# A change to a kernel

A Trainium2 kernel in Tile. Each change is traced through the code before it is run; then its result is given, and at the end why.

## The inputs

From the reference program:

~~~python
D_MODEL = 2048
BATCH = 1
SEQ = 512
DEPTH = 1
DEC_BATCH = 8
DEC_SEQ = 1
PAST_LEN = 256
PAGE_SIZE = 128
M_HEADS = 4
M_DK = 128
M_DV = 256
F_HEADS = 8
F_DH = 128
D_FF = 5632
CONV_W = 3
CHUNK = 128
Q_BLOCK = 128
NORM_EPS = 1e-6
M_QK = M_HEADS * M_DK
M_V = M_HEADS * M_DV
F_W = F_HEADS * F_DH
SPLIT_SIZES = (M_QK, M_QK, M_V, M_V, M_HEADS, M_HEADS, F_W, F_W, F_W, F_HEADS, D_MODEL, D_MODEL)
SPLIT_POINTS = tuple(sum(SPLIT_SIZES[:i + 1]) for i in range(len(SPLIT_SIZES) - 1))
P_IN = sum(SPLIT_SIZES)
IDX_M_FORGET = 5
IDX_F_FORGET = 9
kernel_name = 'hybrid_mlstm_fox_convffn_adaln_step'
~~~

The reference program's inputs, by name, type and shape:

~~~text
x_prompt: float32 [1, 512, 2048]
x_sample: float32 [8, 1, 2048]
c_prompt: float32 [1, 2048]
c_sample: float32 [8, 2048]
cache_k: float32 [1, 20, 128, 8, 128]
cache_v: float32 [1, 20, 128, 8, 128]
cache_logf: float32 [1, 20, 128, 8]
page_table: int32 [8, 2]
state_C: float32 [1, 8, 4, 256, 128]
state_n: float32 [1, 8, 4, 128]
state_m: float32 [1, 8, 4]
state_conv: float32 [1, 8, 2, 5632]
w_ada: float32 [1, 2048, 12288]
b_ada: float32 [1, 12288]
norm1_w: float32 [1, 2048]
w_in: float32 [1, 2048, 10256]
b_in: float32 [1, 10256]
m_hnorm_w: float32 [1, 1024]
f_qnorm_w: float32 [1, 128]
f_knorm_w: float32 [1, 128]
w_proj_a: float32 [1, 1024, 2048]
w_proj_b: float32 [1, 1024, 2048]
w_out: float32 [1, 2048, 2048]
norm2_w: float32 [1, 2048]
w_ffn_in: float32 [1, 2048, 11264]
conv_w: float32 [1, 3, 5632]
conv_b: float32 [1, 5632]
w_ffn_out: float32 [1, 5632, 2048]
~~~

## The kernel

This version passes the check below. Parts that the changes do not touch are left out, as marked.

~~~python
from contextlib import ExitStack
import numpy as np
import concourse.bass as bass
import concourse.tile as tile
from concourse import mybir
from concourse._compat import with_exitstack
from concourse.masks import make_identity
F32 = mybir.dt.float32
F32R = mybir.dt.float32r
BF16 = mybir.dt.bfloat16
I32 = mybir.dt.int32
AF = mybir.ActivationFunctionType
# ... lines 13 to 23 left out
FH = 8
# ... lines 25 to 51 left out
def tile_hybrid_step(ctx: ExitStack, tc: tile.TileContext, I, O):
# ... lines 53 to 56 left out
    wp = ctx.enter_context(tc.tile_pool(name="wp", bufs=3))
    hp = ctx.enter_context(tc.tile_pool(name="hp", bufs=2 * KC))
    sp = ctx.enter_context(tc.tile_pool(name="sp", bufs=33))
    tp = ctx.enter_context(tc.tile_pool(name="tp", bufs=4))
    pa = ctx.enter_context(tc.tile_pool(name="pa", bufs=2, space=bass.MemoryType.PSUM))
    pm = ctx.enter_context(tc.tile_pool(name="pm", bufs=4, space=bass.MemoryType.PSUM))
# ... lines 63 to 71 left out
    def st(name, dt=F32):
        return sp.tile([P, 528], dt, tag="s", name=nm(name))
    def pt(name, dt=F32):
        return sp.tile([P, 528], dt, tag="p", name=nm(name), bufs=9)
# ... lines 76 to 78 left out
        return pm.tile([P, 512], F32, tag="mm", name=nm(name))
# ... lines 80 to 120 left out
    sel = mconst([P, FH], "sel", F32R)
    V.tensor_tensor(sel, ident[:, :FH], ident[:, 32:32 + FH], op=ALU.add)
    def raw_tile():
        return wp.tile([P, 1024], F32, tag="raw", name=nm("raw"), bufs=7)
    def wraw(src):
        raw = raw_tile()
# ... lines 127 to 129 left out
    def wtwo(raw, n=1024):
# ... lines 131 to 134 left out
    def wsplit(src, raw=None):
# ... lines 136 to 153 left out
    def dense(src, xs, name, raw=None):
# ... lines 155 to 490 left out
    raw = raws.pop(0)[0]
# ... lines 492 to 578 left out
        def put(j, f, *a):
            todo[j].append(on(f, *a))
# ... lines 581 to 711 left out
    lfg = mconst([P, NS * NPG, FH], "lfg")
# ... lines 713 to 744 left out
    lfx = mconst([FH, NS], "lfx")
# ... lines 746 to 755 left out
    def g_cumsum():
# ... lines 757 to 769 left out
        mm, m = cm[cur][:MH, :SEQ], cm[1 - cur][:MH, :SEQ]
# ... lines 771 to 777 left out
        nf = st("nf")[:FH, :SEQ]
        S.mul(nf, psf[32:40, :], -1.0)
        R["nF"] = rows_r(nf, FH)
# ... lines 781 to 798 left out
        for hh in range(MH):
# ... lines 800 to 818 left out
        hh = H.i
# ... lines 820 to 826 left out
        H.masks = nmb, dg
    def m_decay(H):
        hh = H.i
        nmb, dg = H.masks
        H.masks = None
        H.we = tiny("we")
        S.activation(H.we[:, :NB], aT[:, :, hh], AF.Exp, bias=nmb[:, SEQ - 1:SEQ])
        H.dts = []
# ... lines 835 to 862 left out
        H.pr = tiny("pr")
# ... lines 864 to 866 left out
        hh = H.i
# ... lines 868 to 870 left out
        H.ssc = ssc = tiny("ssc")
        H.sden = sden = tiny("sden")
# ... lines 873 to 899 left out
        hh = H.i
        Db, Ib = scb[:, hh, 0], scb[:, hh, 1]
        dv = tiny("dv")
        H.cq = cq = tiny("cq")
# ... lines 904 to 933 left out
        H.rd = rd = st("rd")
# ... lines 935 to 956 left out
        H.kt = st("kt")
# ... lines 958 to 966 left out
        H.kt = H.vt = None
# ... lines 968 to 970 left out
        for e in range(2):
            t = H.hm[e][:, SEQ:N]
            V.tensor_tensor(cq[:, e * NS:(e + 1) * NS], cq[:, e * NS:(e + 1) * NS], Ib, op=ALU.mult)
            V.tensor_tensor(t, H.v[e][:, SEQ:N], ssc[:, :NS], op=ALU.mult)
            V.tensor_tensor(t, t, cq[:, e * NS:(e + 1) * NS], op=ALU.add)
            V.tensor_tensor(t, t, sden[:, :NS], op=ALU.mult)
        sq = [pt("sq") for _ in range(2)]
        for e in range(2):
            S.activation(sq[e][:, :N], H.hm[e][:, :N], AF.Square)
        V.tensor_tensor(sq[0][:, :N], sq[0][:, :N], sq[1][:, :N], op=ALU.add)
        H.sq = parts_r(sq[0], V)
    def m_out(H, follows):
        between = [on(m_masks, follows), on(m_decay, follows)] if follows else ()
        r = rsqrt(sums_r(H.sq), 1.0 / 256, add=H.rd, between=between)
        H.rd = None
        for e in range(2):
            t = H.hm[e]
            V.tensor_tensor(t[:, :N], t[:, :N], r[:, :N], op=ALU.mult)
            V.scalar_tensor_tensor(t[:, :N], t[:, :N], col(C_HN + H.i * 2 + e), H.o[e][:, :N],
                                   op0=ALU.mult, op1=ALU.mult)
            ya.append(split(sp, "s", t, "ya"))
        if H.i == MH - 1:
            G.dma_start(O["ns"], nso)
    def three(ps, w, x, first, last):
        for i, (a, b) in enumerate(((w[0], x[0]), (w[0], x[1]), (w[1], x[0]))):
            T.matmul(ps, a, b, start=(first and i == 0), stop=(last and i == 2))
    pending += ada_steps(G1)
    calls[:] = 0, 1, 3
    mheads = [Head() for _ in range(MH)]
    for hh, H in enumerate(mheads):
        H.i, H.vt, H.hm, H.v, H.o = hh, [], [], [], []
        H.q = m_proj("q")
        H.k = m_proj("k")
        if hh == 0:
            bg += [on(m_masks, H), on(m_decay, H)]
        else:
            bg += [None, None]
        bg += [on(m_rows, H), None, None, None]
        for j in range(NB):
            bg += [on(m_scores, H, j), None]
        bg += [on(m_dots, H)]
        H.v = [m_proj("v"), m_proj("v")]
        bg += [None, on(m_values, H, 0), on(m_values, H, 1), on(m_states, H), None, on(m_den, H), None, on(m_bound, H),
               on(m_keys, H), None, None, None, on(m_num, H, 0), None, on(m_num, H, 1), None, on(m_state, H)]
        H.o = [m_proj("o"), m_proj("o")]
        follows = mheads[hh + 1] if hh + 1 < MH else None
        bg += [None] * 9 + [on(m_tokens, H)] + [None] * 6 + [on(m_out, H, follows)]
    H = mheads = follows = None
    dmg = dram([KC, P, N], "dmg")
    def w_gate(j, which):
        i = 1 + 24 + 24 + which * KC + j
        acc = dense(I["w_in"][i], h, "gate")
        sg = st("sgm")
        S.activation(z2(sg), acc, AF.Sigmoid, bias=col(C_BIN + i - 1))
        return sg
    assert not pending
    pending += ada_steps(SC2)
    calls[:] = 0, 1, 2
    sgs = []
    while bg:
        sgs.append(w_gate(len(sgs), 0))
    NG = len(sgs)
    hX = {n: [None] * 8 for n in range(1, 8)}
    for i in range(8):
        (ah, al), (bh, bl) = h[i], h[8 + i]
        hX[1][i], hX[2][i], hX[3][i] = (ah[:, :HN], al[:, :HN]), (bh[:, :HN], bl[:, :HN]), (bh[:, HN:N], bl[:, HN:N])
    dxf = dp.tile([16, P, 528], F32R, tag="dxf", name="dxf")
    def h_sums(i):
        u = [pt("hu") for _ in range(2)]
        for t, c in zip(u, (i, 8 + i)):
            V.tensor_tensor(t[:, :N], h[c][0][:, :N].bitcast(F32), h[c][1][:, :N].bitcast(F32), op=ALU.add)
        b11, b12, b21, b22 = (t[:, o:o + HN] for t in u for o in (0, HN))
        V.tensor_tensor(b11, b11, b12, op=ALU.subtract)
        V.tensor_tensor(b12, b22, b12, op=ALU.subtract)
        V.scalar_tensor_tensor(b22, b22, -1.0, b11, op0=ALU.mult, op1=ALU.subtract)
        V.scalar_tensor_tensor(b21, b22, -1.0, b21, op0=ALU.mult, op1=ALU.subtract)
        for n, f in ((5, b11), (6, b22), (7, b12), (4, b21)):
            t = st("hf", F32R) if n in (5, 6) else pt("hf", F32R)
            hX[n][i] = hi, lo = parts_of(t)
            S.copy(hi, f)
# ... lines 1051 to 1057 stand in the diff
        def __init__(self, gates):
            self.gates = gates
            super().__init__([I["w_in"][49 + g] for g in gates], hX, ORDER)
        def temp(self, name):
            return pt(name)
        def c11(self):
            V.tensor_tensor(self.tt[:, :HN], self.z, self.tt[:, :HN], op=ALU.add)
        def c12(self):
            V.tensor_tensor(self.tg[:, :HN], self.y, self.tg[:, :HN], op=ALU.add)
        def c22(self):
            V.tensor_tensor(self.tt[:, HN:N], self.x, self.tt[:, HN:N], op=ALU.add)
        def out(self, e):
            g = self.gates[e]
            parts = (self.tt[:, :HN], self.tg[:, :HN]) if e == 0 else (self.tg[:, HN:N], self.tt[:, HN:N])
            for z, t in enumerate(parts):
                o = slice(z * HN, (z + 1) * HN)
                if g < KC:
                    V.tensor_tensor(t, t, self.pa[e][:, o], op=ALU.mult)
                G.dma_start((dmg[g] if g < KC else dsg[g - KC])[:, o], t)
        def after(self, r):
            if r > 10:
                return
            b = [col(C_BIN + 48 + g) for g in self.gates]
            if r == 7:
                S.activation(self.tg[:, HN:N], self.x, AF.Sigmoid, bias=b[1], scale=-1.0)
                self.pa = []
                for g in self.gates:
                    self.pa.append(pt("pao") if g < KC else None)
                    if g < KC:
                        nc.sync.dma_start(self.pa[-1][:, :N], dmg[g])
            if r == 8:
                S.activation(self.tt[:, HN:N], self.tt[:, HN:N], AF.Sigmoid, bias=b[1], scale=-1.0)
                S.activation(self.tt[:, :HN], self.tt[:, :HN], AF.Sigmoid, bias=b[0])
                S.activation(self.tg[:, :HN], self.tg[:, :HN], AF.Sigmoid, bias=b[0])
            if r == 9:
                self.out(1)
            if r == 10:
                self.out(0)
                self.__dict__.clear()
    dv = dram([FH, P, N], "dv")
    class ValuePair(GatePair):
        def __init__(self, heads):
            self.heads = heads
            self.chunks = [25 + 3 * hh + 2 for hh in heads]
            Pair.__init__(self, [I["w_in"][i] for i in self.chunks], hX, ORDER)
        def out(self, e):
            hh = self.heads[e]
            parts = (self.tt[:, :HN], self.tg[:, :HN]) if e == 0 else (self.tg[:, HN:N], self.tt[:, HN:N])
            for z, t in enumerate(parts):
                o = slice(z * HN, (z + 1) * HN)
                G.dma_start(dv[hh][:, o], t)
                G.dma_start(O["vT"][:, hh, o], t)
        def after(self, r):
            if r > 10:
                return
            b = [col(C_BIN + i - 1) for i in self.chunks]
            if r == 7:
                S.activation(self.tg[:, HN:N], self.x, AF.Identity, bias=b[1], scale=-1.0)
            if r == 8:
                S.activation(self.tt[:, HN:N], self.tt[:, HN:N], AF.Identity, bias=b[1], scale=-1.0)
                S.activation(self.tt[:, :HN], self.tt[:, :HN], AF.Identity, bias=b[0])
                S.activation(self.tg[:, :HN], self.tg[:, :HN], AF.Identity, bias=b[0])
            if r == 9:
                self.out(1)
            if r == 10:
                self.out(0)
                self.__dict__.clear()
    dqk = dram([2, FH, P, N], "dqk")
    qwc = mconst([P, 1], "qwc")
    V.tensor_scalar(qwc, col(C_QN), -DK ** -0.5, None, op0=ALU.mult)
    nkw = mconst([P, 1], "nkw")
    V.tensor_scalar(nkw, col(C_KN), -1.0, None, op0=ALU.mult)
    mask_m = lt = None
    qkS = mconst([P, 2, 2, NS, 4], "qkS", tag="m2")
    qS, kS = qkS[:, 0], qkS[:, 1]
    class QueryPair(GatePair):
        def __init__(self, hh):
            self.hh = hh
            self.chunks = [25 + 3 * hh, 25 + 3 * hh + 1]
            self.sq, self.parts = {}, {}
# ... lines 1138 to 1180 left out
    def rows_load():
        root["x"], root["r"] = pt("xr"), pt("rb")
        for e in range(2):
            o = slice(e * 64, e * 64 + 64)
            Y.dma_start(root["x"][:, o].rearrange("p (h n) -> p h n", h=FH),
                              dqk[e, :, :, SEQ:N].rearrange("h p n -> p h n"))
            Y.dma_start(root["r"][:, o].rearrange("p (h n) -> p h n", h=FH),
# ... lines 1188 to 1203 left out
    def s_load(i):
# ... lines 1205 to 1208 left out
        W.k[i] = qb, kps
# ... lines 1210 to 1214 left out
    W = Pages()
    W.v, W.k = {}, {}
    sc = mconst([P, NPG, NS, FH], "sc", tag="m1")
    def s_scores(i, part):
        e, b = divmod(i, NS)
        qb, kps = W.k[i]
# ... lines 1221 to 1224 left out
        elif part == 0:
            V.tensor_tensor(kps, kps, qb[:, :512].unsqueeze(1).to_broadcast([P, NPG, 512]), op=ALU.mult)
        else:
            V.tensor_reduce(sc[:, :, b, e * 4:e * 4 + 4], kps.rearrange("p g (h d) -> p g h d", h=4),
                            axis=AX.X, op=ALU.add)
        if part == NPG - 1:
            del W.k[i]
    def run(fs):
        for f in fs:
            f()
    root = {}
    dss, drr = dram([2, FH, N], "dss"), dram([2, FH, N], "drr")
    def f_load(H):
        H.q, H.k, H.rq, H.rk, H.v = (st("fi") for _ in range(5))
        for t, src in ((H.q, dqk[0, H.i]), (H.rq, drr[0, H.i].partition_broadcast(P)), (H.k, dqk[1, H.i]),
                       (H.rk, drr[1, H.i].partition_broadcast(P)), (H.v, dv[H.i])):
            Y.dma_start(t[:, :N], src)
    def f_norm(H):
        for t, w, r in ((H.q, qwc, H.rq), (H.k, nkw, H.rk)):
            V.scalar_tensor_tensor(t[:, :N], t[:, :N], w, r[:, :N], op0=ALU.mult, op1=ALU.mult)
        H.rq = H.rk = None
    def f_keys_out(H):
        Y.dma_start(O["kT"][:, H.i, :], H.k[:, :N])
    heads = []
    for hh in range(FH):
        H = Head()
        H.i, H.p, H.pt, H.fs, H.sm, H.tp = hh, [], {}, {}, {}, {}
        heads.append(H)
    H = None
    gates = list(range(NG, KC + NB2))
    others = [GatePair(gates[2 * i:2 * i + 2]) for i in range(len(gates) // 2)]
    others[1:1] = [ValuePair((2 * i, 2 * i + 1)) for i in range(FH // 2)]
    units = []
    for hh in range(FH):
        units += [QueryPair(hh), others.pop(0)]
    units += others
    late_ada = {}
    def late_load(k):
        late_ada[k] = [wraw(I["w_ada"][k * P:(k + 1) * P, SH2 * DM + e * 1024:SH2 * DM + (e + 1) * 1024])
                       for e in range(2)]
    def late_product(k):
        if k == 0:
            late_ada["ps"] = mm_ps("adp")
        raw = late_ada.pop(k)
        ada_mm(late_ada["ps"], [(k, raw[g // 2][:, g % 2 * 512:(g % 2 + 1) * 512], k == 0, k == KC - 1)
                                for g in range(4)], False)
        if k == KC - 1:
            late_ada["sb"] = ada_out(late_ada.pop("ps"), 4)
    def late_turn():
        ada_store(SH2, late_ada.pop("sb"))
    t0, tq = 7 * (len(units) - 2), 7 * (2 * FH)
    halves = [(j, e) for j in range(NB2, KC) for e in range(2)]
    gw = {}
    def gate_load(n):
        if n < len(halves):
            j, e = halves[n]
            gw[n] = raw_tile()
            Y.dma_start(gw[n], I["w_in"][1 + 24 + 24 + KC + j][:, e * 1024:(e + 1) * 1024])
    def gate_cast(n):
        if n < len(halves):
            raw = gw[n]
            gw[n] = raw, *(wp.tile([P, 1024], F32R, tag=t, name=nm(t)) for t in ("wh", "wl"))
            S.copy(gw[n][1], raw)
    def gate_low(n):
        if n < len(halves):
            raw, wh, wl = gw[n]
            V.tensor_tensor(wl, raw, wh.bitcast(F32), op=ALU.subtract)
            gw[n] = wh, wl
    def gate_split(n):
        gate_cast(n)
        gate_low(n)
    def upper():
        ups = st("ups")
        G.memset(ups[:, :P], 1.0)
        G.affine_select(ups[:, :P], ups[:, :P], pattern=[[-1, P]], compare_op=ALU.is_gt, fill=0.0,
                        base=0, channel_multiplier=1)
        W.ups = ups
    late_steps = {7 * (KC + 2): late_turn, tq + 2: root_load, tq + 5: root_make, tq + 8: rows_load, tq + 11: rows_make,
                  tq + 15: lambda: (s_rows(0), s_rows(1)), t0 + 9: lambda: (hX.pop(5), f_load(heads[0]), upper()),
                  t0 + 8: lambda: (gate_load(0), gate_load(1)),
# ... lines 1305 to 1311 stand in the diff
    late_steps = {t: on(run, f) for t, f in late_steps.items()}
    for k in range(KC):
        late_steps.update({7 * (1 + k) + 3: on(late_load, k), 7 * (1 + k) + 6: on(late_product, k)})
    early = {}
    for j in range(KC):
        if j == KC - 3:
            early = {c: wraw(I["w_pa"][c]) for c in range(j, KC)}
        if j == KC - 2:
            units[0].load((1, 0), (1, 1))
        if j == KC - 1:
            units[0].load((0, 0), (0, 1))
        acc = dense(I["w_pa"][j], ya, "pa", raw=early.pop(j, None))
        if j == KC - 1:
            with tc.high_priority():
                units[0].ahead(-2)
                units[0].ahead(-1)
        if j < NG:
            t = sgs[j]
            V.tensor_tensor(z2(t), acc, z2(t), op=ALU.mult)
        else:
            t = pt("pao")
            S.copy(z2(t), acc)
        G.dma_start(dmg[j], t[:, :N])
        if j % 2 == 0 and j < KC - 2:
            h_sums(j // 2)
        if j == KC - 3:
            h_sums(KC // 2 - 1)
    assert not pending
    ya = sgs = t = None
    T, V, S = (Ordered(tc, e) for e in (T, V, S))
    for n in (7, 4):
        for i in range(8):
            t = st("hf", F32R)
            G.dma_start(t[:, :N], dxf[i + 8 * (n == 4)][:, :N])
            hX[n][i] = parts_of(t)
    run_pairs(units, late_steps, 0)
    hX = units = t = None
    G, Y = (Ordered(tc, e) for e in (G, Y))
    lfd = mconst([FH, NS, FH], "lfd")
    V.tensor_tensor(lfd, lfx.unsqueeze(2).to_broadcast([FH, NS, FH]),
                    ident[:FH, :FH].unsqueeze(1).to_broadcast([FH, NS, FH]), op=ALU.mult)
    lg4 = lfg.rearrange("p (b g) h -> p g b h", g=NPG)
    sbias = mconst([P, NPG, NS, FH], "sbias", tag="m0")
    def s_offsets():
        ups = W.ups
        psb = mm_ps("sbias")
        o0 = psb[:, 0:64].rearrange("p (b h) -> p b h", b=NS)
        o1 = psb[:, 64:128].rearrange("p (b h) -> p b h", b=NS)
        T.matmul(o0, ups[:, :P], lg4[:, 0], start=True, stop=False)
        T.matmul(o0, ones, lg4[:, 1], start=False, stop=False)
        T.matmul(o0, ones[:FH, :], lfd, start=False, stop=True)
        T.matmul(o1, ups[:, :P], lg4[:, 1], start=True, stop=False)
        T.matmul(o1, ones[:FH, :], lfd, start=False, stop=True)
        W.ps = psb
        W.ups = None
    def s_keep():
        V.tensor_copy(sbias, W.ps[:, :128].rearrange("p (g b h) -> p g b h", g=NPG, b=NS))
        W.ps = None
    vS = mconst([P, FH, NS], "vS")
    Y.dma_start(vS, dv[:, :, SEQ:N].rearrange("h p n -> p h n"))
    yf = []
    def highs(src, name, n):
        hi, lo = st(name + "h", F32R), st(name + "l", F32R)
        S.copy(hi[:, :n], src[:, :n])
        return hi, lo
    def lows(parts, src, n):
        hi, lo = parts
        V.tensor_tensor(lo[:, :n], src[:, :n], hi[:, :n].bitcast(F32), op=ALU.subtract)
    def f_split(H):
        H.qr, H.kr = highs(H.q, "fq", SEQ), highs(H.k, "fk", SEQ)
    def f_split_low(H):
        lows(H.qr, H.q, SEQ)
        lows(H.kr, H.k, SEQ)
    def f_values(H):
        H.ps = ps = mm_ps("vtp")
        for j in range(NB):
            T.transpose(ps[:, j * P:(j + 1) * P], H.v[:, j * P:(j + 1) * P], ident)
        H.vt = highs(ps, "fv", 3 * P)
        H.last = st("last")
        S.copy(H.last[:, :P], ps[:, 3 * P:])
        H.v = None
    def f_values_low(H):
        lows(H.vt, H.ps, 3 * P)
        H.ps = None
    def f_forget(H):
        psb = spread(R["nF"], H.i, "nFb")
        H.nf = st("nfb")
# ... lines 1399 to 1405 left out
            three(ps[:, :n], [t[:, i * P:n] for t in H.qr], [t[:, :n] for t in H.kr], True, False)
        T.matmul(ps[:, i * P:n], identb, mask_f, start=False, stop=True)
        H.fs[i] = ps
    def f_max(H, i):
        n = (i + 1) * P
        ps = H.fs.pop(i)
        s = st("fs")
        sm = tiny("sm")
        V.tensor_tensor_reduce(s[:, :n], ps[:, :n], H.nf[:, :n], -1.0, 3e38, ALU.add, ALU.min, sm[:, 0:1])
        S.activation(s[:, :n], s[:, :n], AF.Exp, bias=sm[:, 0:1], scale=-1.0, accum_out=sm[:, 1:2])
        H.p.append(s)
        H.sm[i] = sm
        if i == NB - 1:
            H.q = H.k = H.v = H.qr = H.kr = H.nf = None
    def f_scale(H, i):
        n = (i + 1) * P
        s, sm = H.p[i], H.sm.pop(i)
        V.reciprocal(sm[:, 1:2], sm[:, 1:2])
        V.tensor_scalar(s[:, :n], s[:, :n], sm[:, 1:2], None, op0=ALU.mult)
    def f_turn(H, j):
        w = SEQ - j * P
        ps = mm_ps("fPT")
        for b, c in ((j, 0),) if j != 1 else ((1, 0), (3, w)):
            for i in range(b, NB):
                T.transpose(ps[:, c + (i - b) * P:c + (i - b + 1) * P], H.p[i][:, b * P:(b + 1) * P], ident)
        H.pt[j] = highs(ps, "fp", w)
        H.tp[j] = ps
        if j == 1:
            S.copy(H.last[:, P:2 * P], ps[:, w:w + P])
    def f_turn_low(H, j):
        lows(H.pt[j], H.tp.pop(j), SEQ - j * P)
    def f_attend(H, j):
        if j == 0:
            H.y = mm_ps("fy")
        o = slice(j * P, (j + 1) * P)
        if j < NB - 1:
            three(H.y[:, j * P:], [t[:, o] for t in H.vt], [t[:, :SEQ - j * P] for t in H.pt.pop(j)], j == 0, False)
            H.p = None
            return
        T.matmul(H.y[:, j * P:], H.last[:, :P], H.last[:, P:2 * P], start=False, stop=True)
    def f_result(H):
        yf.append(st("yf"))
        S.copy(yf[-1][:, :SEQ], H.y)
        H.vt = H.last = H.y = None
    pp = st("pp")
    yS = mconst([P, NS, FH], "yS")
    def s_bias():
        V.tensor_tensor(sc, sc, sbias, op=ALU.add)
    def s_turn():
        pqk = pt("pqk")[:, :64]
        V.tensor_tensor(pqk.rearrange("p (b e h) -> p e b h", b=NS, e=2), qS, kS, op=ALU.mult)
        W.ps = ps = mm_ps("sS")
        for g in range(NPG):
            T.transpose(ps[:64, g * P:(g + 1) * P], sc[:, g].rearrange("p b h -> p (b h)"), ident)
        T.matmul(ps[:64, 256:257], pqk, ones[:, 0:1], start=True, stop=True)
    def s_max():
        ps = W.ps
        W.sm = sm = tiny("smx")
        V.tensor_reduce(sm[:64, 0:1], ps[:64, :257], axis=AX.X, op=ALU.max)
        V.tensor_scalar(sm[:64, 0:1], sm[:64, 0:1], -1.0, None, op0=ALU.mult)
        S.activation(pp[:64, :257], ps[:64, :257], AF.Exp, bias=sm[:64, 0:1], accum_out=sm[:64, 1:2])
        W.ps = None
    def s_scale():
        sm = W.sm
        V.reciprocal(sm[:64, 1:2], sm[:64, 1:2])
        V.tensor_scalar(pp[:64, :257], pp[:64, :257], sm[:64, 1:2], None, op0=ALU.mult)
        W.sm = None
    def s_weights():
        W.ps = ps = mm_ps("sPT")
        for g in range(NPG):
            T.transpose(ps[:, g * 64:(g + 1) * 64], pp[:64, g * P:(g + 1) * P], ident[:64, :64])
        T.matmul(ps[:, 128:192], pp[:64, 256:257].to_broadcast([64, P]), ident[:64, :64], start=True, stop=True)
        G.memset(pp[:, :512], 0.0)
    def s_places():
        ps = W.ps
        V.tensor_tensor(yS, ps[:, 128:192].rearrange("p (b h) -> p b h", b=NS),
                         vS.rearrange("p h b -> p b h"), op=ALU.mult)
        pz = pp[:, :512].rearrange("p (g b i) -> p g b i", g=NPG, b=NS)
        V.tensor_copy(pz[:, :, :, :FH], ps[:, :128].rearrange("p (g b h) -> p g b h", g=NPG, b=NS))
        W.pz = pz
# ... lines 1486 to 1492 stand in the diff
        if g == 0:
            W.o = mm_ps("sO")
        for b4 in range(4):
            T.matmul(W.o[32 * b4:32 * b4 + 32, :], W.pz[:, g, n // 4 * 4 + b4, :], W.v.pop(n * 4 + b4)[:, :512],
                     start=(g == 0), stop=(g == NPG - 1), tile_position=(0, 32 * b4))
    def s_copy():
        W.ob = pt("ob")
        S.copy(W.ob[:, :512], W.o)
    def s_heads(i):
        W.ps = ps = mm_ps("sOT")
        for h4 in range(4):
            T.transpose(ps[:, h4 * P:(h4 + 1) * P], W.ob[:, h4 * P:(h4 + 1) * P], ident)
    def s_add(i):
        bg4, e = divmod(i, 2)
        ps = W.ps
        W.ps = None
        for h4 in range(4):
            hh = e * 4 + h4
            V.tensor_tensor(yS[:, bg4 * 4:bg4 * 4 + 4, hh], yS[:, bg4 * 4:bg4 * 4 + 4, hh],
                            ps[:, h4 * P:(h4 + 1) * P].rearrange("p (b i) -> p b i", b=4)[:, :, hh], op=ALU.add)
    plan = {}
    def put(s, f, *a):
        plan.setdefault(s, []).append(on(f, *a))
    def y_split(hh):
        yf[hh] = highs(yf[hh], "yf", SEQ), yf[hh]
    def y_low(hh):
        yf[hh], src = yf[hh]
        lows(yf[hh], src, SEQ)
    def y_sample(hh):
# ... lines 1522 to 1532 stand in the diff
        put(b + 2, f_split, H)
        put(b + 3, f_values, H)
        put(b + 4, f_split_low, H)
        put(b + 5, f_values_low, H)
        for s, i in ((8, 0), (9, 1), (11, 2), (12, 3)):
            put(b + s, f_scores, H, i)
            put(b + s + 1, f_max, H, i)
            put(b + s + 3, f_scale, H, i)
        for j in range(3):
            put(b + 19 + j, f_turn, H, j)
            put(b + 21 + j, f_turn_low, H, j)
# ... lines 1544 to 1578 stand in the diff
        mg[j] = st("sgm")
        nc.sync.dma_start(mg[j][:, :N], dsg[j])
    def gate_out(j, acc):
        t = st("sgm")
        S.activation(z2(t), acc, AF.Identity, bias=col(C_BIN + 48 + KC + j))
        done.append(lambda: Y.dma_start(dsg[j], t[:, :N]))
    done = []
    for n, (j, e) in enumerate(halves):
        if e == 0:
            acc = acc_ps("gate")
        wh, wl = gw.pop(n)
        for k in range(8):
            xh, xl = h[8 * e + k]
            o = slice(k * P, (k + 1) * P)
            for i, (a, b) in enumerate(((wh, xh), (wh, xl), (wl, xh))):
                for z in range(2):
                    T.matmul(acc[:, z, :HN], a[:, o], b[:, z * HN:(z + 1) * HN],
                             start=(e == 0 and k == 0 and i == 0), stop=(e == 1 and k == 7 and i == 2))
            if k in (1, 4) and done:
                done.pop(0)()
            if k == 2:
                gate_cast(n + 2)
            if k == 4:
                gate_low(n + 2)
            if k == 3:
                gate_load(n + 4)
            run(plan.pop(8 * n + k, ()))
        if e == 1:
            done.append(on(gate_out, j, acc[:, :, :HN]))
    while done:
        done.pop(0)()
    assert not plan, plan
    acc = wh = wl = gw = None
    T, V, S, G, Y = nc.tensor, nc.vector, nc.scalar, nc.gpsimd, nc.sync
    order = [j for i in range(8) for j in (i, 8 + i)]
    for j in order[:4]:
        fetch_gate(j)
    h = None
    mX = {n: [None] * 8 for n in range(1, 8)}
    def hl_parts(pool, tag, src, n=N):
        hi, lo = (pool.tile([P, 528], F32R, tag=tag, name=nm("mf")) for _ in range(2))
        S.copy(hi[:, :n], src[:, :n])
        V.tensor_tensor(lo[:, :n], src[:, :n], hi[:, :n].bitcast(F32), op=ALU.subtract)
        return [(hi[:, o:o + HN], lo[:, o:o + HN]) for o in (0, HN)]
    def m_first(i):
        a = mg[i]
        hi, lo = mX[1][i] = parts_of(st("mf", F32R))
        S.copy(hi, a[:, :HN])
        V.tensor_tensor(lo, a[:, :HN], hi.bitcast(F32), op=ALU.subtract)
    def m_second(i):
        mX[2][i], mX[3][i] = hl_parts(hp, "hl", mg[8 + i])
    def quarters(i):
        return [t[:, o:o + HN] for t in (mg[i], mg[8 + i]) for o in (0, HN)]
    def m_sums(i, part):
        b11, b12, b21, b22 = quarters(i)
        if part == 0:
            V.tensor_tensor(b11, b11, b12, op=ALU.subtract)
            V.tensor_tensor(b12, b22, b12, op=ALU.subtract)
        if part == 1:
            V.scalar_tensor_tensor(b22, b22, -1.0, b11, op0=ALU.mult, op1=ALU.subtract)
        if part == 2:
            V.scalar_tensor_tensor(b21, b22, -1.0, b21, op0=ALU.mult, op1=ALU.subtract)
    def m_parts(i, n):
        if n == 5:
            mX[5][i], mX[7][i] = hl_parts(hp, "hl", mg[i])
            return
        f = quarters(i)[3 if n == 6 else 2]
        t = (st if i == 7 else pt)("mf", F32R)
        hi, lo = mX[n][i] = parts_of(t)
        S.copy(hi, f)
        V.tensor_tensor(lo, f, hi.bitcast(F32), op=ALU.subtract)
        if i < 7:
            G.dma_start(dxf[i + 8 * (n == 4)][:, :N], t[:, :N])
    def m_forms(i):
        m_sums(i, 0)
        m_second(i)
        m_sums(i, 1)
        m_parts(i, 5)
        m_sums(i, 2)
        m_parts(i, 6)
# ... lines 1659 to 1749 left out
    for n, j in enumerate(order):
# ... lines 1751 to 1768 left out
        if j >= NB2:
# ... lines 1770 to 1807 left out
        raw = raws.pop((u, o, e))
# ... lines 1809 to 1811 left out
        wh, wl, raw = w
        V.tensor_tensor(wl, raw, wh.bitcast(F32), op=ALU.subtract)
# ... lines 1814 to 1874 left out
        at = st("at")
# ... lines 1876 to 1897 left out
    def beside(some, e, z, ks=range(8)):
# ... lines 1899 to 1916 left out
        at = part[f]
# ... lines 1918 to 1953 left out
    casts, some = [], []
# ... lines 1955 to 1961 left out
    some = [(0, 0, ws[0]), (0, 1, ws[1])]
# ... lines 1963 to 1975 left out
    ws, some = [], []
# ... lines 1977 to 1986 left out
    some = None
# ... lines 1988 to 2105 left out
        raw, b4 = {}, []
# ... lines 2107 to 2233 left out
_OUTS = {
    "yT": [P, KC, N], "kT": [P, FH, N], "vT": [P, FH, N], "lf": [FH, N],
# ... lines 2236 to 2238 left out
def _pack(inp):
# ... lines 2240 to 2260 left out
    for h in range(FH):
# ... lines 2262 to 2278 left out
    d["cache_logf"] = a["cache_logf"].reshape(-1, FH)
# ... lines 2280 to 2308 left out
    I = {k: nc.dram_tensor("in_" + k, v.shape, mybir.dt.from_np(v.dtype), kind="ExternalInput").ap()
         for k, v in arrays.items()}
# ... lines 2311 to 2315 left out
~~~

## The check

Each version is built for the chip and then run in the instruction-level simulator with its race detector on. The run must end, and the outputs must be finite and agree with the reference within bounds. A version can fail by a data race, a semaphore race, a deadlock, NaN or inf, wrong values, a read of memory that it has not written, or a refusal by the build. The simulator fills memory that was never written with NaN and refuses most reads of bytes that still belong to an earlier tile. Tile gives a tile its slot at its first write; tiles of one tag take their slots in the order in which the code first writes them, while other ready work may be reordered; a deadlock over slots is found when the kernel is built. The race detector takes semaphore waits and drains, with what follows from them, as order. Queue order serves between TensorE's matmuls and transposes, except in the row-tile case below; on another engine it does not order a compute instruction's write after an earlier compute instruction's read, whatever the distance. It also counts as data races, when nothing orders them, two engines on one PSUM bank and 32-partition quadrant, reads included; two matmuls from different row tiles of one tiling mode into one bank and quadrant; and two Pool instructions in which different Q7 cores both read or both write the same 16 partitions, the cores being counted from each operand's start partition. A wait on an engine's compute instruction covers its earlier compute instructions. Most reads of SBUF or PSUM bytes last written under another tensor's name are refused, padding included.

## Change 1, to the kernel above

~~~diff
--- before.py
+++ after.py
@@ -1051,7 +1051,7 @@
             V.tensor_tensor(lo, f, hi.bitcast(F32), op=ALU.subtract)
             if n in (7, 4):
                 G.dma_start(dxf[i + 8 * (n == 4)][:, :N], t[:, :N])
-    NB2 = 6
+    NB2 = 8
     assert (NG + NB2) % 2 == 0
     dsg = dram([KC, P, N], "dsg")
     class GatePair(Pair):
@@ -1305,7 +1305,7 @@
                   t0 + 10: lambda: (gate_load(2), gate_load(3)), t0 + 12: on(s_load, 4),
                   t0 + 11: on(gate_split, 0), t0 + 13: lambda: (gate_split(1), f_norm(heads[0]))}
     late_steps = {t: [f] for t, f in late_steps.items()}
-    pages = ((133, 142), (138, 147), (143, 152), (148, 156))
+    pages = ((133, 143), (140, 150), (147, 157), (152, 162))
     for i, (a, b) in enumerate(pages):
         for t, f in ((a, on(s_load, i)), (b, on(s_scores, i, 0)), (b + 2, on(s_scores, i, 1))):
             late_steps.setdefault(t, []).append(f)
@@ -1486,7 +1486,7 @@
         W.ps = None
     def s_gather(i):
         e, g, b = i // 8 % 2, i // 4 % 2, i // 16 * 4 + i % 4
-        W.v[i] = (pt if i // 4 % 2 else st)("vp")
+        W.v[i] = pt("vp")
         gather(W.v[i][:, :512], I["cache_v"], idx_h[e][:, b * NPG + g:b * NPG + g + 1])
     def s_attend(n):
         g = n % 2
@@ -1522,11 +1522,11 @@
         hi, lo = yf[hh]
         S.copy(hi[:, SEQ:N], yS[:, :, hh])
         V.tensor_tensor(lo[:, SEQ:N], yS[:, :, hh], hi[:, SEQ:N].bitcast(F32), op=ALU.subtract)
-    HP = 18
+    HP = 13
     for hh, H in enumerate(heads):
         b = 1 + hh * HP
         if hh:
-            put(b - 18, f_load, H)
+            put(b - 13, f_load, H)
             put(b, f_norm, H)
         put(b + 1, f_forget, H)
         put(b + 4, f_keys_out, H)
@@ -1544,35 +1544,35 @@
         for j in range(NB):
             put(b + 26 + j, f_attend, H, j)
         put(b + 31, f_result, H)
-        put(max(124 + 4 * hh, b + 31), y_split, hh)
-        put(max(124 + 4 * hh, b + 31) + 1, y_low, hh)
+        put(max(96 + 4 * hh, b + 31), y_split, hh)
+        put(max(96 + 4 * hh, b + 31) + 1, y_low, hh)
     put(3, s_offsets)
     put(5, s_keep)
     for i in range(4, 16):
-        b = 8 + 14 * (i - 4) // 2
+        b = 8 + 11 * (i - 4) // 2
         if b > 11:
             put(b - 11, s_load, i)
         put(b, s_scores, i, 0)
         put(b + 2, s_scores, i, 1)
-    put(92, s_bias)
-    put(95, s_turn)
-    put(97, s_max)
-    put(99, s_scale)
-    put(100, s_weights)
-    put(102, s_places)
-    for i in range(12):
-        put(92 + i, s_gather, i)
+    put(71, s_bias)
+    put(74, s_turn)
+    put(76, s_max)
+    put(78, s_scale)
+    put(79, s_weights)
+    put(81, s_places)
+    for i in range(8):
+        put(74 + i, s_gather, i)
     for n in range(8):
-        t = 104 + 6 * n
+        t = 83 + 5 * n
         put(t, s_attend, n)
-        for i in range(n * 4 + 12, min(n * 4 + 16, 32)):
-            put(t + 1 + i % 4 * 6 // 5, s_gather, i)
+        for i in range(n * 4 + 8, min(n * 4 + 12, 32)):
+            put(t + 1 + i % 4 * 5 // 5, s_gather, i)
         if n % 2:
             put(t + 2, s_copy)
-            put(t + 5, s_heads, n // 2)
-            put(t + 7, s_add, n // 2)
+            put(t + 4, s_heads, n // 2)
+            put(t + 6, s_add, n // 2)
     for hh in range(FH):
-        put(157 if hh < FH - 1 else 159, y_sample, hh)
+        put(125 if hh < FH - 1 else 127, y_sample, hh)
     H = None
     mg = [None] * KC
     def fetch_gate(j):
~~~

### Trace

1. The hunks, in order.
- `NB2` 6 to 8: alters `gates`, `units`, `t0`, `halves` and the number of plan steps.
- `pages`: new steps for `s_load`/`s_scores` 0 to 3 inside `run_pairs`.
- `s_gather`: every "vp" tile now comes from `pt` (tag "p", `bufs=9`) instead of half from `st` (tag "s", 33 slots).
- `HP` 18 to 13, `f_load` at b-13: head spacing; tags "s" and "mm" (4 PSUM slots).
- `y_split`/`y_low` base 124 to 96.
- `s_load`/`s_scores` 4 to 15 at stride 11/2; `s_bias` to `s_places` at 71 to 81; 8 gathers ahead instead of 12; `s_attend` at 83+5n; `s_copy`, `s_heads`, `s_add` at t+2, t+4, t+6; `y_sample` at 125/127.

2. Step range. With KC=16, `halves` has 2·(16-8)=16 entries, so the steps run 0 to 127. Head 7 has b=92, so `f_result` is at 123. `y_split` falls at 96, 100, 104, 108, 112, 116, 120 (head 6: b+31=110) and 124, with the last `y_low` at 125. `s_add(3)` is at 118+6=124 and `y_sample` at 125/127. Nothing exceeds 127, so `assert not plan` holds. At 125 `y_sample` covers heads 0 to 6, whose `y_low` ended at 121; head 7's follows at 127.

3. `assert (NG + NB2) % 2 == 0` keeps its parity. `gates` grows by two, which adds one unit and moves `t0` up by 7. NG is set by lines left out, so `t0` cannot be fixed here. `on(s_load, 4)` at `t0 + 12` against the last page step 164 cannot be placed for the same reason.

4. `s_load`/`s_scores` 4 to 15. The values of b are 8, 13, 19, 24, 30, 35, 41, 46, 52, 57, 63, 68. For i=5, b=13>11 gives a load at 2; i=4 is loaded in the late steps. The last reduce is at 70, before `s_bias` at 71, so all of `sc` is written when it is read. With a lead of 11, a tail of 2 and a spacing of 5.5, at most three loads are live. The tiles of `s_load` are in lines left out.

5. Gather indices. 0 to 7 are at steps 74 to 81. For n=0 to 5, i=4n+8..4n+11 are at t+1+i%4, i.e. t+1 to t+4. For n=6, `range(32, 32)` is empty. All 32 are gathered. `s_attend(n)` pops 4n..4n+3: the group for n+2 is gathered by t_n+4, before t_n+10, so no missing key. The index formula is unchanged.

6. Does tag "p" hold its live tiles? It has 9 slots. In this phase the printed users are "pqk", "vp" and "ob".
- 74: `pqk` written by `s_turn`, read by its matmul in the same step; that matmul waits on no later "p" tile, so the slot returns.
- 74 to 81: v0..v7, 8 slots.
- 83: `s_attend(0)` reads v0..3, leaving 4.
- 84 to 87: v8..11, 8 live.
- 88: `s_attend(1)` frees v4..7, leaving 4.
- 89: v12, 5. 90: v13 and `W.ob = pt("ob")`, 7. 91: v14, 8.
- 92: `put(t + 1 + i % 4 * 5 // 5, s_gather, i)` comes before `put(t + 4, s_heads, n // 2)`, so v15 is written first: v8..15 plus ob makes 9. `s_heads(0)` then reads ob and frees it.
- 93: `s_attend(2)` frees v8..11.
The peak is exactly 9 and repeats at n=3 (step 102) and n=5 (step 112). For n=7 no gathers remain. The printed tiles fit with no slot to spare. A tenth tile surviving from `run_pairs` would break this; `root["x"]`, `root["r"]` are read by `rows_make`, whose body is left out.

7. Does tag "mm" fit 4 slots? Per head: nFb b+1 (freed by the copy in its own step), vtp b+3..b+5, scores b+8..9, b+9..10, b+11..12, b+12..13, fPT b+19..21, b+20..22, b+21..23, fy b+26..31. In the frame of head h, head h-1 holds fPT at 6-8, 7-9, 8-10 and head h-2 holds fy at 0-5. Per offset 0 to 12 the head tiles number: 1 (score 12-13, read at 0) +fy=2; 2; 1; 2; 2; 2; 1; 2; at 8 three fPT plus score 0.

8. Offset 8 in detail. `plan` lists run in put order, older heads first, and within head h-1 step b+21 holds `f_turn_low(0)` (put at j=0) before `f_turn(2)`. So one fPT is freed first, leaving fPT1, fPT2 and score 0: 3. Offset 9: `f_turn_low(1)` frees one; `f_max(0)` was put before `f_scores(1)`, giving fPT2 and score 1: 2. Offsets 10 to 12: at most 2 (at 12 `f_max(2)` precedes `f_scores(3)`).

9. Sample tiles on "mm": sbias 3-5, sS 74-76, sPT 79-81, sO 83-90, 93-100, 103-110, 113-120, sOT 92-94, 102-104, 112-114, 122-124. The bases are 66, 79, 92. Offset 8 falls at 74, 87, 100 and 113.
- 74: 3 + sS = 4.
- 87: 3 + sO = 4. 100: the same, 4.
- 113: head 7's fPT1, fPT2, no scores, head 6's fy ended at 110; sO and sOT make 4.
- 93: sO and sOT, fy of head 5 (92-97), nFb of head 7 written first with sOT and fy: at most 4.
- 103, 104: score 2 or 3, sO, sOT, fPT of head 6 ended at 102: 3. At 102 fPT2 is read, score 1 read, sOT: 3.
- 112: fPT0, fPT1, sO freed at 110, sOT: 3.
- 79 to 81: score, fy (79), nFb, sPT: at most 4.
No step needs a fifth slot.

10. `W.ps` and `W.ob` are shared names. `s_turn` 74 and `s_max` 76, then `s_weights` 79 and `s_places` 81, then `s_heads` 92 and `s_add` 94 do not interleave. `W.o` is replaced at 93 after `s_copy` read it at 90. `pp` and `yS` are written at 79 and 81, before `s_attend` at 83. Each gather writes `[:, :512]`, the range the matmul reads, under the same tile.

11. Tag "s". The moved "vp" tiles relieve it by up to eight. A head in flight spans 44 steps: b-13 to b+31. Near step 95 (head 7 offset 3): head 7 holds q, k, v, nf, qr, kr (4), vt (2), last = 11. Head 6 holds 4 p, vt, last = 7. Head 5 holds pt up to 6, vt, last = 9. With yf 0..4 = 5 and `pp`, the sum is 33, and `R["nF"]` may add to it; this needs correcting for frees. `f_attend` at 92, 93, 94 frees the pt pairs of head 5, and `f_values` releases v after its transposes, so about 27 remain. At step 74 (offset 8): next head 5 loads; this head q and k still held with qr, kr, nf, vt, last = 10; previous head 4 p, pt 6, 3 = 13; yf 0..3 = 4: 32. `gate_out` adds one briefly. The margin is thin, and the tags of `s_load` and `R["nF"]` are left out.

12. Weighing. The printed lines give no race, since Tile orders conflicting tile accesses and the printed matmuls keep to one row tile, and no unwritten read. Tag "p" peaks at 9 of 9, "mm" at 4 of 4, and "s" near 32 of 33. The riskiest new access is the gather of v15 at step 92, which takes the ninth slot; it is closed by `s_heads` reading ob in that step and `s_attend` freeing four at 93. A slot deadlock on "s" remains possible through unseen tiles but is not shown. The forecast is a pass.

Verdict before the run: it passes the check (chance of passing: 62 in 100).

### Result

The version passed the check. It also gave the right result on a Trainium2 chip.

## Why change 1 passed

A near version deadlocked:

~~~text
DeadlockException: Deadlock detected!
Tile fpl2128_14233 (needed by I-14268, InstTensorTensor from kernel.py::50) is waiting for a slot of tag 's' of pool 'sp' (bufs=33); all of that tag's slots are held by fi2089_14062, fi2090_14063, fi2091_14064, fi2092_14065, fi2093_14066, fkh2103_14117, fkl2104_14118, fph2119_14196, fph2123_14214, fph2127_14232, fpl2120_14197, fpl2124_14215, fqh2101_14114, fql2102_14115, fs2131_14249, fvh2050_13873, fvh2109_14141, fvl2051_13874, fvl2110_14142, last2052_13876, last2111_14144, nfb2098_14095, pp1800_12680, rows431_2659, vp2099_14097, vp2105_14122, vp2112_14146, vp2114_14161, yf1909_13208, yf1958_ [cut]
[cut]
~~~

From that version to this one:

~~~diff
--- before.py
+++ after.py
@@ -1487,5 +1487,5 @@
     def s_gather(i):
         e, g, b = i // 8 % 2, i // 4 % 2, i // 16 * 4 + i % 4
-        W.v[i] = (pt if i // 4 % 2 else st)("vp")
+        W.v[i] = pt("vp")
         gather(W.v[i][:, :512], I["cache_v"], idx_h[e][:, b * NPG + g:b * NPG + g + 1])
     def s_attend(n):
@@ -1561,10 +1561,10 @@
     put(79, s_weights)
     put(81, s_places)
-    for i in range(12):
-        put(72 + i, s_gather, i)
+    for i in range(8):
+        put(74 + i, s_gather, i)
     for n in range(8):
         t = 83 + 5 * n
         put(t, s_attend, n)
-        for i in range(n * 4 + 12, min(n * 4 + 16, 32)):
+        for i in range(n * 4 + 8, min(n * 4 + 12, 32)):
             put(t + 1 + i % 4 * 5 // 5, s_gather, i)
         if n % 2:
~~~

The binding limit is tag "s" with `bufs=33`. The check states the first half of the rule: a tile takes a slot at its first write. That it keeps the slot until its last read is inferred; the holders that the message lists fit it.

In the near version the waiting tile `fpl2128_14233` is likely the third low part of head 5, written by `f_turn_low` at step 66+23=89. The printed holders number 24 without "vp" and "yf". Four "vp" tiles make 28. Five "yf" tiles (heads 0 to 4; the list is cut) make 33. Those "vp" tiles are likely gathers 8 to 11, sent to `st` at steps 80 to 83 and read only by `s_attend` at 93, after the blocked write.

`W.v[i] = pt("vp")` removes these four. Step 89 then needs 30 slots. `f_max` adds one at 89 and one at 91, a peak of 32 by count.

Tag "p" (`bufs=9`) takes the load only because `for i in range(8)` and `n * 4 + 8` cut the lookahead: eight "vp" tiles plus "ob" make 9 at step 92. Twelve ahead on "p" alone would exceed 9 (not run).

The kernel before the change has the same `st` line. Spacing its heads 18 steps apart, not 13, likely kept fewer head tiles live beside the gathers.

The trace in hindsight. Steps 6 and 9 recount correctly and close tags "p" and "mm". Step 11 missed the tightest place: it counted steps 74 and 95, not 89 to 91, so step 12's "near 32 of 33" is right by accident.

Step 11 is false here:
- "4 p, pt 6, 3 = 13": at step 74 two p tiles remain and the later low parts are unwritten, so at most 8, not 13.
- "last = 11": at offset 3 the three low parts have no slot, so 8. Head 5's `vt` is also read last at step 94, so "about 27 remain" is too high; the count is about 22.

Steps 3 and 4 left open what left-out lines decide, and "freed by the copy in its own step" in step 7 rested on such lines. The pass settles the doubts over unseen tiles on "s" and "p".

To carry over. When a schedule is compressed and tiles move between pool tags, count each tag's live tiles, from first write to last read, at the steps where three heads and the prefetched tiles overlap. Recheck the lookahead depth against the `bufs` of the tag that receives the moved tiles.
